# A change to a kernel

A Trainium2 kernel in raw Bass. Each change is traced through the code before it is run; then its result is given, and at the end why.

## The inputs

From the reference program:

~~~python
D_MODEL = 1024
BATCH = 1
SEQ = 1024
DEPTH = 1
D_MIX = D_MODEL
HEAD_DIM = 64
NSA_HEADS = 8
NSA_KV_HEADS = 2
NSA_GROUP = NSA_HEADS // NSA_KV_HEADS
D_NSA = NSA_HEADS * HEAD_DIM
D_KV = NSA_KV_HEADS * HEAD_DIM
D_CONV = D_MIX - D_NSA
CONV_GROUPS = D_CONV // HEAD_DIM
CONV_WIDTH = 3
N_BRANCH = 3
ROPE_THETA = 500000.0
ROT_DIM = HEAD_DIM // 4
CMP_LEN = 32
CMP_STRIDE = 16
CMP_HIDDEN = 2 * HEAD_DIM
SEL_BLOCK = 64
SEL_TOPK = 16
WINDOW = 512
Q_BLOCK = 64
EPS = 1e-6
NEG_INF = -1e30
FORCE_SCORE = 1e9
SPLIT_SIZES = (D_NSA, 6 * D_KV, N_BRANCH * NSA_HEADS, D_NSA, D_CONV, D_CONV, D_CONV, D_CONV)
D_IN = sum(SPLIT_SIZES)
SPLIT_POINTS = tuple(int(v) for v in np.cumsum(SPLIT_SIZES)[:-1])
kernel_name = "hybrid_nsa_shortconv_layer"
_drawn_inputs = setup_inputs
def setup_inputs(seed: int = 0) -> dict:
    key = jax.random.key(seed)
    ks = jax.random.split(key, 17)
    L = DEPTH
    def nrm(k, shape, scale):
        return jax.random.normal(k, shape, jnp.float32) * scale
    f_in = CMP_LEN * HEAD_DIM
    return {
        "x": nrm(ks[0], (BATCH, SEQ, D_MODEL), 1.0),
        "norm_w": 1.0 + nrm(ks[1], (L, D_MODEL), 0.01),
        "w_in": nrm(ks[2], (L, D_MODEL, D_IN), D_MODEL ** -0.5),
        "q_norm_w": 1.0 + nrm(ks[3], (L, HEAD_DIM), 0.01),
        "k_norm_w": 1.0 + nrm(ks[4], (L, N_BRANCH, HEAD_DIM), 0.01),
        "cmp_k_pos": nrm(ks[5], (L, CMP_LEN, HEAD_DIM), 0.02),
        "cmp_k_w1": nrm(ks[6], (L, f_in, CMP_HIDDEN), f_in ** -0.5),
        "cmp_k_b1": nrm(ks[7], (L, CMP_HIDDEN), 0.01),
        "cmp_k_w2": nrm(ks[8], (L, CMP_HIDDEN, HEAD_DIM), CMP_HIDDEN ** -0.5),
        "cmp_v_pos": nrm(ks[9], (L, CMP_LEN, HEAD_DIM), 0.02),
        "cmp_v_w1": nrm(ks[10], (L, f_in, CMP_HIDDEN), f_in ** -0.5),
        "cmp_v_b1": nrm(ks[11], (L, CMP_HIDDEN), 0.01),
        "cmp_v_w2": nrm(ks[12], (L, CMP_HIDDEN, HEAD_DIM), CMP_HIDDEN ** -0.5),
        "conv_w": nrm(ks[13], (L, CONV_WIDTH, D_CONV), CONV_WIDTH ** -0.5),
        "conv_b": nrm(ks[14], (L, D_CONV), 0.01),
        "w_out": nrm(ks[15], (L, D_MIX, D_MODEL), D_MIX ** -0.5),
    }
def setup_inputs(seed=0):
    import zlib
    import numpy as np
    out = dict(_drawn_inputs(seed))
    spreads = {}
    factors = {'norm_w': 6.551,
     'q_norm_w': 64.0,
     'k_norm_w': 64.0,
     'cmp_k_pos': 64.0,
     'cmp_k_b1': 64.0,
     'cmp_v_pos': 64.0,
     'cmp_v_b1': 200.0,
     'conv_b': 200.0,
     'cmp_k_w1': 7.113,
     'cmp_k_w2': 7.083,
     'cmp_v_w1': 6.85,
     'cmp_v_w2': 5.699}
    for name, (base, spread) in spreads.items():
        noise = np.random.default_rng([zlib.crc32(name.encode()), seed]).standard_normal(out[name].shape)
        drawn = base * np.exp(spread * noise) if base else spread * noise
        out[name] = __import__('jax').numpy.asarray(drawn.astype(out[name].dtype))
    for name, factor in factors.items():
        out[name] = (out[name] * factor).astype(out[name].dtype)
    return out
~~~

## The kernel

This version passes the check below. Parts that the changes do not touch are left out, as marked.

~~~python
from contextlib import ExitStack
import numpy as np
import concourse.bass as bass
from concourse import mybir
F32 = mybir.dt.float32
F32R = mybir.dt.float32r
BF16 = mybir.dt.bfloat16
U16 = mybir.dt.uint16
ALU = mybir.AluOpType
ACT = mybir.ActivationFunctionType
AX = mybir.AxisListType
P = 128
SEQ = 1024
DM = 1024
NT = SEQ // P
NK = DM // P
HD = 64
HEADS, GROUPS = 8, 2
GH = HEADS // GROUPS
ROT = 8
CMP_STRIDE, CMP_LEN = 16, 32
CB = SEQ // CMP_STRIDE
WIN = 512
WT = WIN // P
# ... lines 25 to 35 stand in the diff
for _, _, w, _ in ENTRIES:
    OFFS.append(OFFS[-1] + NK * w)
PIECES = [8 if w == 512 else 5 if w == 280 else 4 for _, _, w, _ in ENTRIES]
FIRST_PIECE = [sum(PIECES[:e]) for e in range(NE + 1)]
# ... lines 40 to 46 left out
S_KV, S_CK, S_X, S_ONE, NSTAT = 64, 96, 97, 105, 106
# ... lines 48 to 53 left out
C_ID, C_COS, C_SIN, C_COSC, C_SINC, C_VALID, C_EPS, NC_ = 0, 128, 192, 256, 264, 272, 273, 274
# ... lines 55 to 57 left out
P_CW, P_CB, P_B1, P_POS, P_W2, NPAR = 0, 12, 16, 18, 50, 178
# ... lines 59 to 162 left out
def hybrid_layer(nc: bass.Bass, x, xcm, wpack, wside, wout, normw, qnorm, knorm, par, const, maskc, out):
    with ExitStack() as ctx:
        def sb(name, shape, dt=F32, c=ctx):
            return c.enter_context(nc.sbuf_tensor(name, shape, dt))
        cst = sb("cst", [P, NC_])
        maskb = sb("maskb", [P, NB_], BF16)
        gate = sb("gate", [P, NT, 3 * HEADS])
# ... lines 170 to 174 left out
        prm = sb("prm", [P, NPAR])
        nw = sb("nw", [P, NK])
        with ExitStack() as c:
            xlow = sb("xlow", [P, 4, SEQ], F32, c)
        kst = sb("kst", [P, 2, GROUPS, SEQ], F32R)
        val = sb("val", [P, 2, NT, GROUPS, P], F32R)
        mixn = sb("mixn", [P, 4, SEQ])
        with ExitStack() as c:
            xch = sb("xch", [P, 16, P], F32R, c)
            xcl = sb("xcl", [P, 16, P], F32R, c)
        mixc = sb("mixc", [P, 4, SEQ])
        qp = sb("qp", [P, 16 * 512])
        with ExitStack() as c:
            hh = sb("hh", [P, NK, SEQ], F32R, c)
            hl = sb("hl", [P, NK, SEQ], F32R, c)
        with ExitStack() as c:
            woh = sb("woh", [P, NK, DM], F32R, c)
# ... lines 192 to 200 stand in the diff
                w2l = sb("w2l", [P, 2, HD], F32R, d)
                stat = sb("stat", [P, 5, NSTAT], F32, d)
                qtmp = sb("qtmp", [P, 4 * 256], F32, d)
                hid = sb("hid", [P, 4, P], F32, d)
# ... lines 205 to 210 stand in the diff
                    fh[s] = sb(f"fh{s}", [P, 512], F32R, d)
                    fl[s] = sb(f"fl{s}", [P, 512], F32R, d)
# ... lines 213 to 229 left out
        with ExitStack() as c:
            pj = [c.enter_context(nc.psum_tensor(f"pj{s}", [P, 512], F32)) for s in range(4)]
            xt = [c.enter_context(nc.psum_tensor(f"xt{s}", [P, 512], F32)) for s in range(4)]
# ... lines 233 to 237 left out
        def sem(name):
            return ctx.enter_context(nc.semaphore(name))
        const_in, param_in, normw_in = sem("const_in"), sem("param_in"), sem("normw_in")
        x_in = [sem(f"x_in{s}") for s in range(NK + 1)]
        raw_in = [sem(f"raw_in{s}") for s in range(4)]
        scratch_set = sem("scratch_set")
# ... lines 244 to 252 stand in the diff
        sq_ready, sq_read = sem("sq_ready"), sem("sq_read")
        head_std = sem("head_std")
        th_ready, q_normed = sem("th_ready"), sem("q_normed")
        blocks_ready, xch_ready, xcl_ready = sem("blocks_ready"), sem("xch_ready"), sem("xcl_ready")
        hid_done, hid_pre, hid_tanh, hid_act = sem("hid_done"), sem("hid_pre"), sem("hid_tanh"), sem("hid_act")
        hdh_ready, hdl_ready, cmp_done = sem("hdh_ready"), sem("hdl_ready"), sem("cmp_done")
        ck_raw, ck_std, cv_hi, cv_ready = sem("ck_raw"), sem("ck_std"), sem("cv_hi"), sem("cv_ready")
        ck_sum = sem("ck_sum")
        keys_normed, kt_done, kt_hi, kt_ready = sem("keys_normed"), sem("kt_done"), sem("kt_hi"), sem("kt_ready")
        gate_raw, gate_tanh = sem("gate_raw"), sem("gate_tanh")
# ... lines 263 to 285 left out
        hdh, hdl = kend[:, 0, 0:P], kend[:, 1, 0:P]
        tiles = lambda ap, t: ap[:, t * P:(t + 1) * P]
# ... lines 288 to 297 stand in the diff
        tp_end, pv_end = transposes_until()
        first_item = [sum(items_of(a) for a in range(e)) for e in range(NE + 1)]
        releases, ra, rd = [], 0, 0
        kind_of = [kind for kind, *_ in ENTRIES for _ in range(ITEMS.get(kind, 4))]
        for kind, *_ in ENTRIES:
            for _ in range(ITEMS.get(kind, 4)):
                ra += kind in ("q", "kv", "kc")
                rd += kind in ("kv", "kc", "z")
                releases.append((ra, rd))
# ... lines 307 to 322 stand in the diff
            return gate[:, i, c:c + 1]
        def sel_probs(i, h):
# ... lines 325 to 349 left out
        def _(sp):
            sp.dma_start(nw[:, :], normw).then_inc(normw_in, 16)
            def weights(p):
                e, j = PIECE_OF[p]
                w = piece_width(e)
                if p >= 4:
                    sp.wait_ge(wh_ready, p - 3)
                    sp.wait_ge(wl_ready, p - 3)
                sp.dma_start(raw[p % 4][:, 0:w], wpack[:, OFFS[e] + j * w:OFFS[e] + (j + 1) * w])\
                    .then_inc(raw_in[p % 4], 16)
            weights(0)
            for hf in range(2):
                sp.dma_start(xk(0)[:, hf * 512:(hf + 1) * 512], xcm[0:P, hf * 512:(hf + 1) * 512]).then_inc(x_in[NK * hf], 16)
            for k in range(1, NK):
                sp.dma_start(xk(k), xcm[k * P:(k + 1) * P, :]).then_inc(x_in[k], 16)
                weights(k)
            sp.dma_start(cst[:, :], const).then_inc(const_in, 16)
            sp.dma_start(prm[:, :], par).then_inc(param_in, 16)
# ... lines 368 to 377 stand in the diff
                if h >= 2:
                    sp.wait_ge(fl_ready, h - 1)
# ... lines 380 to 383 left out
            def output_weights(j):
                k, cols = wout_piece(j)
# ... lines 386 to 409 left out
        def _(pool):
            chain = 0
            def link(ins):
                nonlocal chain
                chain += 1
                ins.then_inc(pool_chain, 1)
                pool.wait_ge(pool_chain, chain)
            def weights(p):
                e, j = PIECE_OF[p]
                w = piece_width(e)
                s, c = piece_place(e, j)
                pool.wait_ge(wh_ready, p + 1)
                nc.gpsimd.tensor_tensor(wl[s][:, c:c + w], raw[p % 4][:, 0:w], wh[s][:, c:c + w].bitcast(F32), ALU.subtract)\
                    .then_inc(wl_ready, 1)
# ... lines 424 to 445 stand in the diff
                    .then_inc(fl_ready, 1)
            def copy_queries(u):
# ... lines 448 to 454 left out
            def copy_last_keys(u):
                i, g = UNITS[u]
# ... lines 457 to 472 stand in the diff
            pool.wait_ge(q_normed, 2)
            copy_queries(0)
            pool.wait_ge(kt_ready, 9)
# ... lines 476 to 508 left out
        def _(act):
            A = nc.scalar.activation
            def weights(p):
                if p >= FIRST_PIECE[NE]:
                    return
                e, j = PIECE_OF[p]
                w = piece_width(e)
                s, c = piece_place(e, j)
                act.wait_ge(raw_in[p % 4], 16 * (p // 4 + 1))
                slot_free(act, e)
                nc.scalar.copy(wh[s][:, c:c + w], raw[p % 4][:, 0:w]).then_inc(wh_ready, 1)
            def pieces(e):
                return range(FIRST_PIECE[e], FIRST_PIECE[e + 1])
            def channel_hi(k):
                for hf in range(2 if k == 0 else 1):
                    cols = slice(hf * 512, (hf + 1) * 512) if k == 0 else slice(0, SEQ)
                    act.wait_ge(x_in[k + NK * hf], 16)
                    A(hh[:, k, cols], xk(k)[:, cols], ACT.Copy, scale=nw[:, k:k + 1]).then_inc(hh_ready, 1)
            def channel_sq(k):
                if k >= 3:
                    act.wait_ge(sq_added, k - 2)
# ... lines 530 to 536 stand in the diff
            def item(e, m):
                kind, _, _, idx = ENTRIES[e]
                n = first_item[e] + m
                bank = qbank(m) if e == E_Q else pj[n % 4]
                act.wait_ge(item_done, n + 1)
                if kind in ("q", "kv"):
                    tk = (0 if kind == "q" else NT + NT * idx) + m
                    if tk >= 2:
                        act.wait_ge(sq_read, tk - 1)
# ... lines 546 to 566 stand in the diff
                    nc.scalar.copy(blocks[f][0:HD, 0, hf * 512:(hf + 1) * 512], bank[0:HD, :])
                    nc.scalar.copy(blocks[f][HD:P, 0, o:o + 512 - s], bank[0:HD, s:512]).then_inc(act_rel, 1)
                elif kind == "z":
                    if m == 0:
                        act.wait_ge(sq_read, 3 * NT)
                    else:
                        act.wait_ge(dve_rel, releases[n - 1][1])
                    A(sq[:, 0, :], bank[:, :], ACT.Tanh, scale=0.5).then_inc(th_ready, 1)
# ... lines 575 to 577 left out
            def hidden(f):
                act.wait_ge(hid_pre, f + 1)
                A(hid[:, 1], hid[:, 0], ACT.Tanh, scale=0.5).then_inc(hid_tanh, 1)
                act.wait_ge(hid_act, f + 1)
                if f == 1:
                    act.wait_ge(cmp_done, 1)
                A(hdh, hid[:, 2], ACT.Copy, scale=0.5).then_inc(hdh_ready, 1)
            def block_hi(f):
                act.wait_ge(blocks_ready, f + 1)
                if f == 1:
                    act.wait_ge(hid_done, 1)
                v = blocks[f].rearrange("p g (c l) -> p l g c", l=CMP_STRIDE)
                o = xch[:, :, :].rearrange("p l (g c) -> p l g c", g=GROUPS)
                for g in range(GROUPS):
                    ins = nc.scalar.copy(o[:, :, g], v[:, :, g])
                ins.then_inc(xch_ready, 1)
            def half_hi(h):
                act.wait_ge(fraw_in[h % 2], 16 * (h // 2 + 1))
                half_free(act, h)
                nc.scalar.copy(fh[h % 3][:, :], fraw[h % 2][:, :]).then_inc(fh_ready, 1)
            act.wait_ge(scratch_set, 1)
            A(stat[:, 1, S_ONE:S_ONE + 1], stat[:, 0, S_ONE:S_ONE + 1], ACT.Sqrt)
            def root(lo, count, width, done):
                A(stat[:, 1, lo:lo + count], stat[:, 0, lo:lo + count], ACT.Sqrt, scale=1.0 / width,
                  bias=cst[:, C_EPS:C_EPS + 1]).then_inc(done, 1)
# ... lines 603 to 608 left out
            channel_sq(NK - 1)
            for p in pieces(E_KV0):
# ... lines 611 to 638 stand in the diff
                act.wait_ge(tp_done, tpn + 1)
                if u >= 1:
                    act.wait_ge(s_done, 8 * u)
                nc.scalar.copy(qh[:, :, :], tp[tpn % 2][:, :].rearrange("p (h q) -> p h q", h=GH)).then_inc(qh_ready, 1)
                tpn += 1
# ... lines 644 to 687 stand in the diff
            ins.then_inc(cv_hi, 1)
            half_hi(2)
            item(E_Z, 3)
            def side(f):
                kind, t, _ = TILES[f // 2]
                cols = slice(f % 2 * 512, (f % 2 + 1) * 512)
# ... lines 694 to 791 left out
        def _(dve):
            V = nc.vector
            chain = 0
            def link(ins):
                nonlocal chain
                chain += 1
                ins.then_inc(dve_chain, 1)
                dve.wait_ge(dve_chain, chain)
            def inv_std(lo, n, width, ready, count):
                s = lambda r: stat[:, r, lo:lo + n]
                dve.wait_ge(ready, count)
                V.tensor_scalar(s(3), s(0), 1.0 / width, EPS, ALU.mult, ALU.add)
                link(V.reciprocal(s(2), s(1)))
                link(V.tensor_tensor(s(4), s(2), s(2), ALU.mult))
                link(V.scalar_tensor_tensor(s(4), s(4), -0.5, s(3), ALU.mult, ALU.mult))
                link(V.scalar_tensor_tensor(s(2), s(4), 1.5, s(2), ALU.add, ALU.mult))
            def rope(v, cos, sin, tmp):
                a, b = v[..., 0:ROT], v[..., ROT:2 * ROT]
                V.tensor_tensor(tmp[0], a, cos, ALU.mult)
                V.tensor_tensor(tmp[1], b, sin, ALU.mult)
                V.tensor_tensor(tmp[2], b, cos, ALU.mult)
                link(V.tensor_tensor(tmp[3], a, sin, ALU.mult))
                V.tensor_tensor(a, tmp[0], tmp[1], ALU.subtract)
                return V.tensor_tensor(b, tmp[2], tmp[3], ALU.add)
            def item(e, m):
                kind, _, _, idx = ENTRIES[e]
                n = first_item[e] + m
                bank = pj[n % 4]
                if kind == "q":
                    dve.wait_ge(sq_ready, m + 1)
                    V.tensor_reduce(stat[:, 0, 8 * m:8 * m + 8], sq[:, m % 2, :].rearrange("p (h d) -> p h d", h=8),
                                    AX.X, ALU.add).then_inc(sq_read, 1)
                    return
                if kind == "kv":
                    tk = NT + NT * idx + m
                    lo = S_KV + 16 * idx + 2 * m
                    dve.wait_ge(sq_ready, tk + 1)
                    V.tensor_reduce(stat[:, 0, lo:lo + 2], sq[:, tk % 2, 0:128].rearrange("p (h d) -> p h d", h=2),
                                    AX.X, ALU.add).then_inc(sq_read, 1)
# ... lines 831 to 842 stand in the diff
                cols = slice(hf * 512, (hf + 1) * 512)
                if kind == "kc":
                    o, s = (0, 16) if hf == 0 else (496, 0)
                    V.tensor_copy(blocks[f][0:HD, 1, cols], bank[HD:P, :])
                    V.tensor_copy(blocks[f][HD:P, 1, o:o + 512 - s], bank[HD:P, s:512]).then_inc(dve_rel, 1)
# ... lines 848 to 854 left out
            def channel_lo(k):
                for hf in range(2 if k == 0 else 1):
                    cols = slice(hf * 512, (hf + 1) * 512) if k == 0 else slice(0, SEQ)
                    dve.wait_ge(hh_ready, k + hf + (k > 0) + 1)
                    V.scalar_tensor_tensor(hl[:, k, cols], xk(k)[:, cols], nw[:, k:k + 1], hh[:, k, cols].bitcast(F32),
                                           ALU.mult, ALU.subtract).then_inc(hl_ready, 1)
            def channel_add(k):
                dve.wait_ge(x_sq, k + 1)
                if k >= 2:
                    dve.wait_ge(sq_added, k - 1)
# ... lines 865 to 880 stand in the diff
                channel_lo(k)
                if k >= 2:
                    channel_add(k - 1)
            channel_add(NK - 1)
# ... lines 885 to 893 left out
            rsq = stat[:, 4, S_X:S_X + NT]
            V.tensor_tensor(rsq, r, r, ALU.mult).then_inc(r_ready, 1)
            for hf in range(2):
                V.tensor_copy(rb[:, 4 * hf:4 * hf + 4, :], r[:, 4 * hf:4 * hf + 4].unsqueeze(2).to_broadcast([P, 4, P]))\
                    .then_inc(rb_ready, 1)
            for m in range(NT):
# ... lines 900 to 920 stand in the diff
                inv_std(0, 64, HD, head_std, 2)
                v = stat[:, 2, 0:64].rearrange("p (t h) -> p t h", t=NT)
                link(V.tensor_tensor(v, v, r.unsqueeze(2).to_broadcast([P, NT, 8]), ALU.mult))
            def normalise_q(idx):
# ... lines 925 to 937 stand in the diff
                link(V.tensor_tensor(v, v, s.unsqueeze(3).to_broadcast(wide), ALU.mult))
                link(V.tensor_tensor(v, v, hnorm[:, 2 + idx, :].unsqueeze(1).unsqueeze(1).to_broadcast(wide), ALU.mult))
                link(rope(v, cos.unsqueeze(2).to_broadcast(some), sin.unsqueeze(2).to_broadcast(some), tmp))
                for g in range(GROUPS):
                    ins = V.tensor_copy(krow[:, :, g, 1, :], krow[:, :, g, 0, :])
                ins.then_inc(keys_normed, 1)
            tpn = ptn = 0
            def queries(u):
                nonlocal tpn
                dve.wait_ge(qh_ready, u + 1)
                V.tensor_tensor(ql[:, :, :], tp[tpn % 2][:, :].rearrange("p (h q) -> p h q", h=GH),
                                qh[:, :, :].bitcast(F32), ALU.subtract).then_inc(tp_read, 1)
                tpn += 1
            def keys_lo(first, n0, b):
# ... lines 952 to 1023 stand in the diff
                cols = slice(f % 2 * 512, (f % 2 + 1) * 512)
                mc = mixc[:, t, cols]
# ... lines 1026 to 1139 left out
        def _(pe):
# ... lines 1141 to 1189 left out
            def item(e, m):
                kind, _, w, _ = ENTRIES[e]
                n = first_item[e] + m
                before = n - 8 if e == E_KV0 and m < 4 else n - 4
                pe.wait_ge(act_rel, releases[before][0])
                if releases[before][1]:
                    pe.wait_ge(dve_rel, releases[before][1])
                bank = pj[n % 4]
                for k in range(NK):
                    if m == 0 and k % 2 == 0:
                        need = FIRST_PIECE[e] - (-(k + 2) * w // piece_width(e))
                        pe.wait_ge(wh_ready, need)
# ... lines 1202 to 1211 stand in the diff
                        c = slice(k * w, (k + 1) * w)
                        ins = three(bank[:, 0:w], hh[:, k, s], hl[:, k, s], wh[v][:, c], wl[v][:, c],
                                    k == 0, k == NK - 1)
# ... lines 1215 to 1221 left out
            def hidden(e, f):
                pe.wait_ge(wh_ready, FIRST_PIECE[e + 1])
                pe.wait_ge(wl_ready, FIRST_PIECE[e + 1])
                pe.wait_ge(xcl_ready, f + 1)
                if f == 1:
                    pe.wait_ge(hid_pre, 1)
                for l in range(CMP_STRIDE):
                    c = slice(l * P, (l + 1) * P)
                    ins = three(xt[2][:, 0:P], wh[SLOT[e]][:, c], wl[SLOT[e]][:, c], xch[:, l, :], xcl[:, l, :],
                                l == 0, l == CMP_STRIDE - 1)
                ins.then_inc(hid_done, 1)
            def compressed(f):
                pe.wait_ge(hdl_ready, f + 1)
                pe.wait_ge(w2_ready, 1)
                if f == 1:
                    pe.wait_ge(ck_raw, 2)
                three(xt[3][:, 0:HD], hdh, hdl, w2h[:, f, :], w2l[:, f, :], True, True)\
                    .then_inc(cmp_done, 1)
            def key_transposes(first, last, n0, normed):
                pe.wait_ge(keys_normed, normed)
                for n in range(first, last):
                    g, hf = divmod(n, 2)
# ... lines 1244 to 1250 stand in the diff
            q_tp = {}
            def queries(u):
# ... lines 1253 to 1335 left out
                    sums_transposes()
            for m in range(NT):
# ... lines 1338 to 1364 stand in the diff
            for p in range(4):
                channels(p)
            pe.wait_ge(kt_ready, 9)
# ... lines 1368 to 1370 left out
            pe.wait_ge(act_rel, releases[-1][0])
            pe.wait_ge(dve_rel, releases[-1][1])
# ... lines 1373 to 1435 left out
    pos = (np.arange(NT)[None, :] * P + r).astype(np.float32)
# ... lines 1437 to 1464 left out
    pos = [a(v)[0].reshape(2, 16, HD).transpose(0, 2, 1).reshape(P, 16) for v in (cmp_k_pos, cmp_v_pos)]
    params = [a(conv_w)[0].reshape(3, 4, P).transpose(2, 1, 0).reshape(P, 12), a(conv_b)[0].reshape(4, P).T,
              a(cmp_k_b1)[0].reshape(P, 1), a(cmp_v_b1)[0].reshape(P, 1), *pos, a(cmp_k_w2)[0], a(cmp_v_w2)[0]]
    ins = {
        "x": a(x)[0], "xcm": a(x)[0].T, "wpack": np.concatenate(packed, 1), "wside": np.concatenate(side, 1), "wout": a(w_out)[0],
        "normw": a(norm_w)[0].reshape(NK, P).T, "qnorm": a(q_norm_w), "knorm": a(k_norm_w)[0], "par": np.concatenate(params, 1),
        "const": constants(), "maskc": mask_constants(),
    }
# ... lines 1473 to 1479 left out
~~~

## The check

Each version is built for the chip and then run in the instruction-level simulator with its race detector on. The run must end, and the outputs must be finite and agree with the reference within bounds. A version can fail by a data race, a semaphore race, a deadlock, NaN or inf, wrong values, a read of memory that it has not written, or a refusal by the build. The simulator fills memory that was never written with NaN and refuses most reads of bytes that still belong to an earlier tile.

## Change 1, to the kernel above

~~~diff
--- before.py
+++ after.py
@@ -25,11 +25,10 @@
 EPS = 1e-6
 NEG = -1e30
 assert SEQ // 64 <= 16, "every selection block is among the top 16"
-ENTRIES = [("q", 0, 512, 0), ("kv", 768, 256, 0), ("kc", 512, 256, 0), ("kv", 1024, 280, 1),
+ENTRIES = [("q", 0, 512, 0), ("kv", 768, 256, 0), ("kv", 1024, 280, 1), ("kc", 512, 256, 0),
            ("w1", 0, 256, 0), ("z", 1304, 256, 0), ("w1", 1, 256, 1)]
-E_Q, E_KV0, E_KC, E_KV1, E_W0, E_Z, E_W1 = range(7)
-E_KV, E_W = (E_KV0, E_KV1), (E_W0, E_W1)
-SLOT = [None, 0, 1, 0, 1, 1, 0]
+E_Q, E_KV0, E_KV1, E_KC, E_W0, E_Z, E_W1 = range(7)
+SLOT = [None, 0, 1, 0, 1, 0, 1]
 NE = len(ENTRIES)
 ITEMS = {"q": NT, "kv": NT, "w1": 0}
 OFFS = [0]
@@ -192,9 +191,9 @@
             wol = sb("wol", [P, NK, DM], F32R, c)
             with ExitStack() as d:
                 wh, wl = [None, None], [None, None]
-                for s in range(2):
-                    wh[s] = sb(f"wh{s}", [P, NK * (280 - 24 * s)], F32R, d)
-                    wl[s] = sb(f"wl{s}", [P, NK * (280 - 24 * s)], F32R, d)
+                for s in (1, 0):
+                    wh[s] = sb(f"wh{s}", [P, NK * (256 + 24 * s)], F32R, d)
+                    wl[s] = sb(f"wl{s}", [P, NK * (256 + 24 * s)], F32R, d)
                 sq = sb("sq", [P, 2, 512], F32, d)
                 hnorm = sb("hnorm", [P, 4, HD], F32, d)
                 w2h = sb("w2h", [P, 2, HD], F32R, d)
@@ -205,6 +204,7 @@
                 ckr = sb("ckr", [P, 2, HD], F32, d)
                 cksq = sb("cksq", [P, HD], F32, d)
                 cktmp = sb("cktmp", [P, 4, ROT], F32, d)
+                hbias = sb("hbias", [P, 2], F32, d)
             with ExitStack() as d:
                 fh, fl = [None] * 3, [None] * 3
                 for s in range(3):
@@ -244,9 +244,9 @@
         masks_in, w2_hi, w2_ready = sem("masks_in"), sem("w2_hi"), sem("w2_ready")
         x_sq, sq_added, sums_turned = sem("x_sq"), sem("sq_added"), sem("sums_turned")
         x_sum, x_std, r_ready = sem("x_sum"), sem("x_std"), sem("r_ready")
-        rb_ready, rb_turned, rows_ready = sem("rb_ready"), sem("rb_turned"), sem("rows_ready")
+        rb_ready, rb_turned = sem("rb_ready"), sem("rb_turned")
         hh_ready, hl_ready, q_low = sem("hh_ready"), sem("hl_ready"), sem("q_low")
-        xs_ready, hs_ready, ls_dve, ls_pool = sem("xs_ready"), sem("hs_ready"), sem("ls_dve"), sem("ls_pool")
+        xs_ready, hs_ready, ls_ready = sem("xs_ready"), sem("hs_ready"), sem("ls_ready")
         q_sums = sem("q_sums")
         wh_ready, wl_ready = sem("wh_ready"), sem("wl_ready")
         item_done, act_rel, dve_rel = sem("item_done"), sem("act_rel"), sem("dve_rel")
@@ -288,10 +288,11 @@
         raw = [qp[:, 512 * s:512 * (s + 1)] for s in range(4)]
         stage = qp[:, 4 * 512:8 * 512]
         qn = qp[:, 8 * 512:16 * 512].rearrange("p (t c) -> p t c", t=NT)
-        krow = stage.rearrange("p (t g u d) -> p t g u d", t=NT, g=GROUPS, u=2)
+        krows = [mixn[:, 2:4, :].rearrange("p a s -> p (a s)"), stage]
+        krows = [v.rearrange("p (t g u d) -> p t g u d", t=NT, g=GROUPS, u=2) for v in krows]
         blocks = [mixn[:, 2 * f:2 * f + 2, :] for f in range(2)]
         xsq = [mixn[:, 0, :], mixn[:, 1, :], mixn[:, 2, :]]
-        sums, rows = mixn[:, 0, :], mixn[:, 3, :]
+        sums = mixn[:, 0, :]
         rb = mixn[:, 1, :].rearrange("p (t c) -> p t c", t=NT)
         xk = lambda k: xlow[:, k, :] if k < 4 else mixc[:, k - 4, :]
         qbank = lambda t: pj[t] if t < 4 else xt[t - 4]
@@ -307,16 +308,11 @@
         def slot_free(eng, e):
             if e == E_KV0:
                 eng.wait_ge(q_low, 1)
-            elif e == E_KC:
-                eng.wait_ge(item_done, first_item[E_Q + 1])
-            elif e == E_KV1:
-                eng.wait_ge(item_done, first_item[E_KV0 + 1])
-            elif e == E_W0:
-                eng.wait_ge(item_done, first_item[E_KC + 1])
-            elif e == E_Z:
+            elif e in (E_KV1, E_KC, E_W0, E_Z):
+                before = {E_KV1: E_Q, E_KC: E_KV0, E_W0: E_KV1, E_Z: E_KC}[e]
+                eng.wait_ge(item_done, first_item[before + 1])
+            elif e == E_W1:
                 eng.wait_ge(hid_done, 1)
-            elif e == E_W1:
-                eng.wait_ge(item_done, first_item[E_KV1 + 1])
         def gate_of(s, branch):
             i, g = UNITS[s // 8]
             c = 3 * (GH * g + s % 4) + branch
@@ -368,10 +364,10 @@
             sp.dma_start(hnorm[:, 0, :], qnorm.to_broadcast([P, HD])).then_inc(param_in, 16)
             for b in range(3):
                 sp.dma_start(hnorm[:, 1 + b, :], knorm[b:b + 1, :].to_broadcast([P, HD])).then_inc(param_in, 16)
-            for p in range(NK, FIRST_PIECE[E_KC + 1]):
+            for p in range(NK, FIRST_PIECE[E_KV1 + 1]):
                 weights(p)
             sp.dma_start(maskb[:, :].bitcast(U16), maskc).then_inc(masks_in, 16)
-            for p in range(FIRST_PIECE[E_KC + 1], FIRST_PIECE[NE]):
+            for p in range(FIRST_PIECE[E_KV1 + 1], FIRST_PIECE[NE]):
                 weights(p)
             sp.wait_ge(hid_done, 2)
             for h in range(NHALF):
@@ -424,22 +420,6 @@
             def entry_weights(e):
                 for p in range(FIRST_PIECE[e], FIRST_PIECE[e + 1]):
                     weights(p)
-            def scaled_lo(hf):
-                cols = slice(hf * 512, (hf + 1) * 512)
-                for k in range(4, NK):
-                    pool.wait_ge(hs_ready, 8 * hf + k + 1)
-                    nc.gpsimd.tensor_tensor(hl[:, k, cols], xk(k)[:, cols], hh[:, k, cols].bitcast(F32), ALU.subtract)\
-                        .then_inc(ls_pool, 1)
-            def block_lo(f):
-                pool.wait_ge(xch_ready, f + 1)
-                v = blocks[f].rearrange("p g (c l) -> p l g c", l=CMP_STRIDE)
-                o = xcl[:, :, :].rearrange("p l (g c) -> p l g c", g=GROUPS)
-                hi = xch[:, :, :].rearrange("p l (g c) -> p l g c", g=GROUPS).bitcast(F32)
-                if f == 1:
-                    pool.wait_ge(hid_done, 1)
-                for g in range(GROUPS):
-                    ins = nc.gpsimd.tensor_tensor(o[:, :, g], v[:, :, g], hi[:, :, g], ALU.subtract)
-                ins.then_inc(xcl_ready, 1)
             def half_lo(h):
                 pool.wait_ge(fh_ready, h + 1)
                 nc.gpsimd.tensor_tensor(fl[h % 3][:, :], fraw[h % 2][:, :], fh[h % 3][:, :].bitcast(F32), ALU.subtract)\
@@ -457,16 +437,8 @@
                 if u >= 2:
                     pool.wait_ge(s_done, 8 * u - 8)
                 nc.gpsimd.tensor_copy(kend[:, g, 0:P], kst[:, 1, g, i * P:(i + 1) * P].bitcast(F32)).then_inc(kend_ready, 1)
-            for e in (E_Q, E_KV0, E_KC):
+            for e in range(NE):
                 entry_weights(e)
-            for hf in range(2):
-                scaled_lo(hf)
-            entry_weights(E_KV1)
-            block_lo(0)
-            entry_weights(E_W0)
-            entry_weights(E_Z)
-            block_lo(1)
-            entry_weights(E_W1)
             for h in range(3):
                 half_lo(h)
             pool.wait_ge(item_done, first_item[E_Z + 1])
@@ -530,7 +502,7 @@
                 A(xsq[1 + k % 2] if k else sums, xk(k), ACT.Square).then_inc(x_sq, 1)
             def scaled_hi(hf, ks):
                 cols = slice(hf * 512, (hf + 1) * 512)
-                act.wait_ge(item_done, first_item[E_KV0] + 4 * (hf + 1))
+                act.wait_ge(item_done, first_item[E_KV1] + 4 * (hf + 1))
                 for k in ks:
                     act.wait_ge(xs_ready, 8 * hf + k + 1)
                     nc.scalar.copy(hh[:, k, cols], xk(k)[:, cols]).then_inc(hs_ready, 1)
@@ -546,21 +518,14 @@
                     if kind == "q":
                         A(sq[:, tk % 2, :], bank[:, :], ACT.Square).then_inc(sq_ready, 1)
                         nc.scalar.copy(qn[:, m, :], bank[:, :]).then_inc(act_rel, 1)
-                    elif idx == 0:
-                        if m == 0:
+                    else:
+                        if idx == 0 and m == 0:
                             act.wait_ge(r_ready, 1)
                         r = stat[:, 2, S_X + m:S_X + m + 1]
                         A(sq[:, tk % 2, 0:128], bank[:, 0:128], ACT.Square, scale=r).then_inc(sq_ready, 1)
-                        A(krow[:, m, :, 0, :], bank[:, 0:128].rearrange("p (g d) -> p g d", g=GROUPS), ACT.Copy, scale=r)
+                        A(krows[idx][:, m, :, 0, :], bank[:, 0:128].rearrange("p (g d) -> p g d", g=GROUPS), ACT.Copy, scale=r)
                         A(val[:, idx, m, :, 0:HD], bank[:, 128:256].rearrange("p (g d) -> p g d", g=GROUPS), ACT.Copy,
                           scale=r).then_inc(act_rel, 1)
-                    else:
-                        A(sq[:, tk % 2, 0:128], bank[:, 0:128], ACT.Square).then_inc(sq_ready, 1)
-                        if m == 0:
-                            act.wait_ge(kt_done, 4)
-                        nc.scalar.copy(krow[:, m, :, 0, :], bank[:, 0:128].rearrange("p (g d) -> p g d", g=GROUPS))
-                        nc.scalar.copy(val[:, idx, m, :, 0:HD],
-                                       bank[:, 128:256].rearrange("p (g d) -> p g d", g=GROUPS)).then_inc(act_rel, 1)
                 elif kind == "kc":
                     f, hf = divmod(m, 2)
                     o, s = (0, 16) if hf == 0 else (496, 0)
@@ -611,28 +576,24 @@
                 weights(p)
             for m in range(NT):
                 item(E_Q, m)
+            for p in pieces(E_KV1)[:3]:
+                weights(p)
             act.wait_ge(const_in, 16)
             act.wait_ge(x_sum, 1)
             root(S_X, NT, DM, x_std)
             for m in range(NT):
                 item(E_KV0, m)
-                if m < 4:
-                    weights(pieces(E_KC)[m])
-                if m == 1:
-                    for hf in range(2):
-                        act.wait_ge(rb_turned, hf + 1)
-                        nc.scalar.copy(rows[:, hf * 512:(hf + 1) * 512], xt[2 + hf][:, :]).then_inc(rows_ready, 1)
-                if m in (4, 5):
-                    scaled_hi(0, range(4 * m - 16, 4 * m - 12))
-            scaled_hi(1, range(NK))
+                if m == 0:
+                    for p in pieces(E_KV1)[3:]:
+                        weights(p)
+            act.wait_ge(sq_read, 2 * NT)
+            root(S_KV, 16, HD, head_std)
+            for p in pieces(E_KC):
+                weights(p)
             act.wait_ge(param_in, 80)
             nc.scalar.copy(w2h[:, :, :], prm[:, P_W2:P_W2 + 128].rearrange("p (f d) -> p f d", f=2)).then_inc(w2_hi, 1)
-            act.wait_ge(sq_read, 2 * NT)
-            root(S_KV, 16, HD, head_std)
             act.wait_ge(q_sums, 1)
             root(0, 64, HD, head_std)
-            for p in pieces(E_KV1):
-                weights(p)
             tpn = ptn = 0
             def queries(u):
                 nonlocal tpn
@@ -644,44 +605,47 @@
             def keys_hi(first, n0, b):
                 for n in (first, first + 1):
                     key_hi(n0 + n, kst[:, b, n // 2, (n % 2) * 512:(n % 2 + 1) * 512])
-            for m in range(4):
-                item(E_KC, m)
-                if m == 1:
-                    block_hi(0)
-            keys_hi(0, 0, 0)
+            for m in range(NT):
+                item(E_KV1, m)
+                if m == 2:
+                    keys_hi(0, 0, 0)
+                if m == 4:
+                    keys_hi(2, 0, 0)
+                if m in (4, 5):
+                    scaled_hi(0, range(4 * m - 16, 4 * m - 12))
+            scaled_hi(1, range(NK))
+            act.wait_ge(sq_read, 3 * NT)
+            root(S_KV + 16, 16, HD, head_std)
             for p in pieces(E_W0):
                 weights(p)
-            keys_hi(2, 0, 0)
-            for m in range(4):
-                item(E_KV1, m)
-            hidden(0)
+            item(E_KC, 0)
+            item(E_KC, 1)
+            block_hi(0)
+            item(E_KC, 2)
+            item(E_KC, 3)
             for p in pieces(E_Z):
                 weights(p)
+            hidden(0)
+            for p in pieces(E_W1):
+                weights(p)
             block_hi(1)
-            for m in range(4, NT):
-                item(E_KV1, m)
-                if m == 5:
-                    act.wait_ge(cmp_done, 1)
-                    A(cksq[:, :], xt[3][:, 0:HD], ACT.Square).then_inc(ck_raw, 1)
-                    nc.scalar.copy(ckr[:, 0, :], xt[3][:, 0:HD]).then_inc(ck_raw, 1)
-                    act.wait_ge(ck_sum, 1)
-                    root(S_CK, 1, HD, ck_std)
-            act.wait_ge(sq_read, 3 * NT)
-            root(S_KV + 16, 16, HD, head_std)
+            item(E_Z, 0)
+            keys_hi(0, 4, 1)
+            act.wait_ge(cmp_done, 1)
+            A(cksq[:, :], xt[3][:, 0:HD], ACT.Square).then_inc(ck_raw, 1)
+            nc.scalar.copy(ckr[:, 0, :], xt[3][:, 0:HD]).then_inc(ck_raw, 1)
+            act.wait_ge(ck_sum, 1)
+            root(S_CK, 1, HD, ck_std)
+            item(E_Z, 1)
+            keys_hi(2, 4, 1)
+            hidden(1)
             act.wait_ge(gate_raw, NT)
             A(gate[:, :, :], gate[:, :, :], ACT.Tanh, scale=0.5).then_inc(gate_tanh, 1)
-            for p in pieces(E_W1):
-                weights(p)
-            item(E_Z, 0)
-            act.wait_ge(kt_done, 5)
+            half_hi(0)
+            half_hi(1)
+            item(E_Z, 2)
+            act.wait_ge(kt_done, 9)
             nc.scalar.copy(kend[:, :, P:P + CB], xt[0][:, 0:P].rearrange("p (g c) -> p g c", g=GROUPS)).then_inc(kt_hi, 1)
-            item(E_Z, 1)
-            hidden(1)
-            keys_hi(0, 5, 1)
-            half_hi(0)
-            item(E_Z, 2)
-            half_hi(1)
-            keys_hi(2, 5, 1)
             act.wait_ge(cmp_done, 2)
             for g in range(GROUPS):
                 ins = nc.scalar.copy(vcmp[:, g, 0:HD], xt[3][g * HD:(g + 1) * HD, 0:HD])
@@ -831,12 +795,11 @@
                     dve.wait_ge(act_rel, releases[n][0])
                     raw_v = bank[:, 128:256].rearrange("p (g d) -> p g d", g=GROUPS)
                     hi_v = val[:, idx, m, :, 0:HD].bitcast(F32)
-                    if idx == 0:
-                        V.scalar_tensor_tensor(val[:, idx, m, :, HD:P], raw_v, stat[:, 2, S_X + m:S_X + m + 1], hi_v,
-                                               ALU.mult, ALU.subtract).then_inc(dve_rel, 1)
-                    else:
-                        V.tensor_copy(gate[:, m, :], bank[:, 256:280]).then_inc(gate_raw, 1)
-                        V.tensor_tensor(val[:, idx, m, :, HD:P], raw_v, hi_v, ALU.subtract).then_inc(dve_rel, 1)
+                    r = stat[:, 2, S_X + m:S_X + m + 1]
+                    if idx == 1:
+                        V.tensor_scalar(gate[:, m, :], bank[:, 256:280], r, None, ALU.mult).then_inc(gate_raw, 1)
+                    V.scalar_tensor_tensor(val[:, idx, m, :, HD:P], raw_v, r, hi_v, ALU.mult, ALU.subtract)\
+                        .then_inc(dve_rel, 1)
                     return
                 dve.wait_ge(item_done, n + 1)
                 f, hf = divmod(m, 2)
@@ -865,16 +828,16 @@
                 V.tensor_tensor(sums, sums, xsq[1 + k % 2], ALU.add).then_inc(sq_added, 1)
             def rescale(hf, ks):
                 cols = slice(hf * 512, (hf + 1) * 512)
-                dve.wait_ge(rows_ready, hf + 1)
+                dve.wait_ge(rb_turned, hf + 1)
                 for k in ks:
-                    V.scalar_tensor_tensor(xk(k)[:, cols], xk(k)[:, cols], nw[:, k:k + 1], rows[:, cols],
+                    V.scalar_tensor_tensor(xk(k)[:, cols], xk(k)[:, cols], nw[:, k:k + 1], xt[2 + hf][:, :],
                                            ALU.mult, ALU.mult).then_inc(xs_ready, 1)
             def scaled_lo(hf):
                 cols = slice(hf * 512, (hf + 1) * 512)
-                for k in range(4):
+                for k in range(NK):
                     dve.wait_ge(hs_ready, 8 * hf + k + 1)
                     V.tensor_tensor(hl[:, k, cols], xk(k)[:, cols], hh[:, k, cols].bitcast(F32), ALU.subtract)\
-                        .then_inc(ls_dve, 1)
+                        .then_inc(ls_ready, 1)
             V.memset(stat[:, 0, S_ONE:S_ONE + 1], 1.0).then_inc(scratch_set, 1)
             dve.wait_ge(normw_in, 16)
             for k in range(NK):
@@ -900,21 +863,17 @@
                 item(E_KV0, m)
                 if m in (2, 3):
                     rescale(0, range(4 * m - 8, 4 * m - 4))
-                if m == 3:
-                    dve.wait_ge(r_ready, 1)
-                    raw_sums = stat[:, 0, 0:64].rearrange("p (t h) -> p t h", t=NT)
-                    V.tensor_tensor(raw_sums, raw_sums, rsq.unsqueeze(2).to_broadcast([P, NT, 8]), ALU.mult)\
-                        .then_inc(q_sums, 1)
-                if m == 4:
-                    rescale(1, range(2))
-                    scaled_lo(0)
-                if m in (5, 6):
-                    rescale(1, range(3 * m - 13, 3 * m - 10))
-            scaled_lo(1)
+                if m in (4, 5):
+                    rescale(1, range(4 * m - 16, 4 * m - 12))
+            dve.wait_ge(r_ready, 1)
+            raw_sums = stat[:, 0, 0:64].rearrange("p (t h) -> p t h", t=NT)
+            V.tensor_tensor(raw_sums, raw_sums, rsq.unsqueeze(2).to_broadcast([P, NT, 8]), ALU.mult).then_inc(q_sums, 1)
             dve.wait_ge(w2_hi, 1)
             V.tensor_tensor(w2l[:, :, :], prm[:, P_W2:P_W2 + 128].rearrange("p (f d) -> p f d", f=2),
                             w2h[:, :, :].bitcast(F32), ALU.subtract).then_inc(w2_ready, 1)
             link(V.tensor_scalar(hnorm[:, 0, :], hnorm[:, 0, :], 0.125, None, ALU.mult))
+            tail = hnorm[:, 0:1, 2 * ROT:HD].to_broadcast([P, 3, HD - 2 * ROT])
+            link(V.tensor_tensor(hnorm[:, 1:4, 2 * ROT:HD], hnorm[:, 1:4, 2 * ROT:HD], tail, ALU.mult))
             cos = cst[:, C_COS:C_COS + 64].rearrange("p (t r) -> p t r", t=NT)
             sin = cst[:, C_SIN:C_SIN + 64].rearrange("p (t r) -> p t r", t=NT)
             def query_std():
@@ -925,13 +884,15 @@
                 v = qn[:, :, idx * 256:(idx + 1) * 256].rearrange("p t (h d) -> p t h d", h=4)
                 s = stat[:, 2, 0:64].rearrange("p (t h) -> p t h", t=NT)[:, :, 4 * idx:4 * idx + 4]
                 tmp = [qtmp[:, 256 * k:256 * (k + 1)].rearrange("p (t h r) -> p t h r", t=NT, h=4) for k in range(4)]
-                wide, some = [P, NT, 4, HD], [P, NT, 4, ROT]
+                wide, turned, some = [P, NT, 4, HD], [P, NT, 4, 2 * ROT], [P, NT, 4, ROT]
                 link(V.tensor_tensor(v, v, s.unsqueeze(3).to_broadcast(wide), ALU.mult))
-                link(V.tensor_tensor(v, v, hnorm[:, 0, :].unsqueeze(1).unsqueeze(1).to_broadcast(wide), ALU.mult))
+                w = hnorm[:, 0, 0:2 * ROT].unsqueeze(1).unsqueeze(1).to_broadcast(turned)
+                link(V.tensor_tensor(v[..., 0:2 * ROT], v[..., 0:2 * ROT], w, ALU.mult))
                 rope(v, cos.unsqueeze(2).to_broadcast(some), sin.unsqueeze(2).to_broadcast(some), tmp).then_inc(q_normed, 1)
             def normalise_k(idx):
                 inv_std(S_KV + 16 * idx, 16, HD, head_std, 1 + 2 * idx)
                 s = stat[:, 2, S_KV + 16 * idx:S_KV + 16 * idx + 16].rearrange("p (t h) -> p t h", t=NT)
+                krow = krows[idx]
                 v = krow[:, :, :, 0, :]
                 tmp = [krow[:, :, :, 1, ROT * k:ROT * (k + 1)] for k in range(4)]
                 wide, some = [P, NT, 2, HD], [P, NT, 2, ROT]
@@ -952,72 +913,79 @@
                 for n in (first, first + 1):
                     key_lo(n0 + n, kst[HD:P, b, n // 2, (n % 2) * 512:(n % 2 + 1) * 512])
             def positions(f):
+                dve.wait_ge(act_rel, releases[first_item[E_KC] + 2 * f + 1][0])
                 dve.wait_ge(dve_rel, releases[first_item[E_KC] + 2 * f + 1][1])
-                dve.wait_ge(act_rel, releases[first_item[E_KC] + 2 * f + 1][0])
+                V.tensor_copy(blocks[f][:, 0, SEQ - 16:SEQ], prm[:, P_POS + 16 * f:P_POS + 16 * (f + 1)])
+                V.memset(blocks[f][HD:P, 1, SEQ - 16:SEQ], 0.0).then_inc(blocks_ready, 1)
+            def block_lo(f):
+                dve.wait_ge(xch_ready, f + 1)
+                if f == 1:
+                    dve.wait_ge(hid_done, 1)
+                v = blocks[f].rearrange("p g (c l) -> p l g c", l=CMP_STRIDE)
+                o = xcl[:, :, :].rearrange("p l (g c) -> p l g c", g=GROUPS)
+                hi = xch[:, :, :].rearrange("p l (g c) -> p l g c", g=GROUPS).bitcast(F32)
                 for g in range(GROUPS):
-                    v = blocks[f][:, g, :].rearrange("p (c l) -> p c l", l=CMP_STRIDE)
-                    pos = prm[:, P_POS + 16 * f:P_POS + 16 * (f + 1)].unsqueeze(1).to_broadcast([P, CB, CMP_STRIDE])
-                    ins = V.tensor_tensor(v, v, pos, ALU.add)
-                ins.then_inc(blocks_ready, 1)
+                    ins = V.tensor_tensor(o[:, :, g], v[:, :, g], hi[:, :, g], ALU.subtract)
+                ins.then_inc(xcl_ready, 1)
             def hidden(f):
                 dve.wait_ge(hid_done, f + 1)
-                dve.wait_ge(xcl_ready, f + 1)
-                V.tensor_scalar(hid[:, 0], xt[2][:, 0:P], prm[:, P_B1 + f:P_B1 + f + 1], None, ALU.add)\
-                    .then_inc(hid_pre, 1)
+                link(V.tensor_tensor(hbias[:, f:f + 1], xt[2][:, CB - 1:CB], prm[:, P_B1 + f:P_B1 + f + 1], ALU.add))
+                V.tensor_scalar(hid[:, 0], xt[2][:, 0:P], hbias[:, f:f + 1], None, ALU.add).then_inc(hid_pre, 1)
                 dve.wait_ge(hid_tanh, f + 1)
                 V.scalar_tensor_tensor(hid[:, 2], hid[:, 1], 1.0, hid[:, 0], ALU.add, ALU.mult).then_inc(hid_act, 1)
                 dve.wait_ge(hdh_ready, f + 1)
                 V.scalar_tensor_tensor(hdl, hid[:, 2], 0.5, hdh.bitcast(F32), ALU.mult, ALU.subtract)\
                     .then_inc(hdl_ready, 1)
-            for f in range(2):
-                for g in range(GROUPS):
-                    link(V.memset(blocks[f][HD:P, g, SEQ - 16:SEQ], 0.0))
             normalise_k(0)
-            for m in range(4):
-                item(E_KC, m)
-                if m == 1:
-                    positions(0)
-            keys_lo(0, 0, 0)
+            for m in range(NT):
+                item(E_KV1, m)
+                if m == 2:
+                    keys_lo(0, 0, 0)
+                if m == 3:
+                    query_std()
+                if m == 4:
+                    keys_lo(2, 0, 0)
+                if m == 5:
+                    scaled_lo(0)
+            scaled_lo(1)
+            item(E_KC, 0)
+            normalise_q(0)
+            item(E_KC, 1)
+            positions(0)
+            item(E_KC, 2)
+            block_lo(0)
+            item(E_KC, 3)
             positions(1)
-            keys_lo(2, 0, 0)
-            for m in range(4):
-                item(E_KV1, m)
-                if m == 1:
-                    query_std()
-                    normalise_q(0)
+            normalise_k(1)
             hidden(0)
-            for m in range(4, NT):
-                item(E_KV1, m)
-                if m == 5:
-                    dve.wait_ge(ck_raw, 2)
-                    V.tensor_reduce(stat[:, 0, S_CK:S_CK + 1], cksq[:, :], AX.X, ALU.add).then_inc(ck_sum, 1)
-                    inv_std(S_CK, 1, HD, ck_std, 1)
-                    c = ckr[:, 0, :]
-                    link(V.scalar_tensor_tensor(c, c, stat[:, 2, S_CK:S_CK + 1], hnorm[:, 1, :], ALU.mult, ALU.mult))
-                    link(rope(c, cst[:, C_COSC:C_COSC + ROT], cst[:, C_SINC:C_SINC + ROT],
-                              [cktmp[:, k, :] for k in range(4)]))
-                    V.tensor_copy(ckr[:, 1, :], c).then_inc(keys_normed, 1)
-            normalise_k(1)
             item(E_Z, 0)
-            dve.wait_ge(kt_hi, 5)
+            block_lo(1)
+            keys_lo(0, 4, 1)
+            dve.wait_ge(ck_raw, 2)
+            V.tensor_reduce(stat[:, 0, S_CK:S_CK + 1], cksq[:, :], AX.X, ALU.add).then_inc(ck_sum, 1)
+            inv_std(S_CK, 1, HD, ck_std, 1)
+            c = ckr[:, 0, :]
+            link(V.scalar_tensor_tensor(c, c, stat[:, 2, S_CK:S_CK + 1], hnorm[:, 1, :], ALU.mult, ALU.mult))
+            link(rope(c, cst[:, C_COSC:C_COSC + ROT], cst[:, C_SINC:C_SINC + ROT], [cktmp[:, k, :] for k in range(4)]))
+            V.tensor_copy(ckr[:, 1, :], c).then_inc(keys_normed, 1)
+            item(E_Z, 1)
+            keys_lo(2, 4, 1)
+            hidden(1)
+            normalise_q(1)
+            dve.wait_ge(gate_tanh, 1)
+            link(V.tensor_scalar(gate[:, :, :], gate[:, :, :], 0.5, 0.5, ALU.mult, ALU.add))
+            g0 = gate[:, 0, :].rearrange("p (h b) -> p h b", b=3)[:, :, 0]
+            link(V.tensor_scalar(g0, g0, cst[:, C_VALID:C_VALID + 1], None, ALU.mult))
+            item(E_Z, 2)
+            dve.wait_ge(kt_hi, 9)
             low = kend[HD:P, :, P:P + CB]
             V.tensor_tensor(low, xt[0][HD:P, 0:P].rearrange("p (g c) -> p g c", g=GROUPS), low.bitcast(F32),
                             ALU.subtract).then_inc(kt_ready, 1)
-            normalise_q(1)
-            item(E_Z, 1)
-            hidden(1)
-            keys_lo(0, 5, 1)
-            item(E_Z, 2)
-            keys_lo(2, 5, 1)
             dve.wait_ge(cv_hi, 1)
             for g in range(GROUPS):
                 ins = V.tensor_tensor(vcmp[:, g, HD:P], xt[3][g * HD:(g + 1) * HD, 0:HD],
                                       vcmp[:, g, 0:HD].bitcast(F32), ALU.subtract)
             ins.then_inc(cv_ready, 1)
-            dve.wait_ge(gate_tanh, 1)
-            link(V.tensor_scalar(gate[:, :, :], gate[:, :, :], 0.5, 0.5, ALU.mult, ALU.add))
-            g0 = gate[:, 0, :].rearrange("p (h b) -> p h b", b=3)[:, :, 0]
-            link(V.tensor_scalar(g0, g0, cst[:, C_VALID:C_VALID + 1], None, ALU.mult))
             item(E_Z, 3)
             def side(f):
                 kind, t, _ = TILES[f // 2]
@@ -1202,10 +1170,7 @@
                         pe.wait_ge(wl_ready, need)
                     if e == E_KC and m < 2:
                         pe.wait_ge(hs_ready, 8 * m + k + 1)
-                        if k < 4:
-                            pe.wait_ge(ls_dve, 4 * m + k + 1)
-                        else:
-                            pe.wait_ge(ls_pool, 4 * m + k - 3)
+                        pe.wait_ge(ls_ready, 8 * m + k + 1)
                     v = SLOT[e]
                     if kind == "kv":
                         s = slice(m * P, (m + 1) * P)
@@ -1244,7 +1209,7 @@
                     if n0 + n >= 2:
                         pe.wait_ge(kt_ready, n0 + n - 1)
                     for j in range(4):
-                        kk = krow[:, 4 * hf + j, g].rearrange("p u d -> p (u d)")
+                        kk = krows[n0 // 4][:, 4 * hf + j, g].rearrange("p u d -> p (u d)")
                         ins = nc.tensor.transpose(xt[(n0 + n) % 2][:, j * P:(j + 1) * P], kk, ident)
                     ins.then_inc(kt_done, 1)
             tpn = ptn = 0
@@ -1338,27 +1303,25 @@
                 item(E_KV0, m)
                 if m == 1:
                     rows_transposes()
+            for m in range(NT):
+                item(E_KV1, m)
+                if m == 2:
+                    key_transposes(0, 2, 0, 1)
+                if m == 4:
+                    key_transposes(2, 4, 0, 1)
             for m in range(4):
                 item(E_KC, m)
-            key_transposes(0, 2, 0, 1)
-            item(E_KV1, 0)
-            key_transposes(2, 4, 0, 1)
-            for m in range(1, 4):
-                item(E_KV1, m)
             hidden(E_W0, 0)
-            for m in range(4, NT):
-                item(E_KV1, m)
-                if m == 5:
-                    compressed(0)
             item(E_Z, 0)
-            pe.wait_ge(keys_normed, 2)
-            pe.wait_ge(kt_ready, 3)
+            key_transposes(0, 2, 4, 2)
+            compressed(0)
+            item(E_Z, 1)
+            key_transposes(2, 4, 4, 2)
+            hidden(E_W1, 1)
+            item(E_Z, 2)
+            pe.wait_ge(keys_normed, 3)
+            pe.wait_ge(kt_ready, 7)
             nc.tensor.transpose(xt[0][:, 0:P], ckr[:, :, :].rearrange("p u d -> p (u d)"), ident).then_inc(kt_done, 1)
-            item(E_Z, 1)
-            hidden(E_W1, 1)
-            key_transposes(0, 2, 5, 3)
-            item(E_Z, 2)
-            key_transposes(2, 4, 5, 3)
             compressed(1)
             item(E_Z, 3)
             pe.wait_ge(cv_ready, 1)
~~~

### Trace

**Step 1. The diff, hunk by hunk.**
- ENTRIES: `kv` 1 moves ahead of `kc`; SLOT becomes `[None,0,1,0,1,0,1]`.
- `wh`/`wl`: slot 1 is allocated first at 280 columns, slot 0 at 256.
- `hbias` [P,2] is added.
- Semaphores: `rows_ready` goes; `ls_dve` and `ls_pool` become `ls_ready`.
- `krows` has two places, `mixn[:, 2:4]` and `stage`; `rows` goes.
- `slot_free` is rewritten; the sync queue moves the mask load.
- Pool loses `scaled_lo` and `block_lo`.
- ACT: `scaled_hi` waits on KV1 items, KV1 evacuation scales by `r`, and the main order changes (`keys_hi(0,0,0)` at KV1 m==2, `keys_hi(2,0,0)` at m==4).
- DVE: gate and value scaling by `r`, `rescale` from `xt[2+hf]`, full `scaled_lo`, folded norm tails, positions in a pad block, new order.
- PE: `ls_ready` wait, `krows[n0 // 4]`, new order.

**Step 2. Pieces and slots.** PIECES are 8,4,5,4,4,4,4, so FIRST_PIECE is 0,8,12,17,21,25,29,33. KV1 (width 280) uses slot 1, which has 8*280 columns. The others need 8*256 and fit. The total for both slots is unchanged. KV1 waits for the Q items, KC (slot 0) for the KV0 items, W0 (slot 1) for KV1, Z (slot 0) for KC, W1 (slot 1) for `hid_done` 1. Each is the last reader of its slot.

**Step 3. Do `fh`/`fl` land on live weights?** They take 6*2048 = 12288 bytes, covering `wh1` (8960) and part of `wl1`. W1 sits there until `hid_done` 2. `sp.wait_ge(hid_done, 2)` stands before the half loads, and `half_hi` waits `fraw_in`. That wait protects the slot.

**Step 4. `head_std` counts.** ACT increments for S_KV, then for the query sums, then for S_KV+16: 1, 2, 3. DVE waits 1 in `normalise_k(0)`, 2 in `query_std`, 3 in `normalise_k(1)`. Each count names the intended root.

**Step 5. `krows[0]` in `mixn[:, 2:4]`.** It overlaps `xsq[2]` and `blocks[1]`. The first write follows `act.wait_ge(r_ready, 1)`, after the sums. `blocks[1]` is written from KC item 2, after ACT and DVE have passed `keys_hi(2,0,0)` and `keys_lo(2,0,0)`, hence after transpose 4. `krows[1]` is `stage`, columns 2048 to 4095 of `qp`, clear of `raw` and `qn`.

**Step 6. `rescale` operand.** DVE now reads `xt[2 + hf]` beside two SBUF operands. Only one tensor input is in PSUM, which the Trainium skill's PSUM page permits. `rb_turned` orders it after the transposes, and `hidden` rewrites `xt[2]` only after KC, which needs the rescaled data.

**Step 7. Who else owns the bytes of `xk(0..3)`?** `xk(k)` is `xlow[:, k, :]` for k < 4. The allocation reads:
`with ExitStack() as c: xlow = sb("xlow", [P, 4, SEQ], F32, c)`, then `kst = sb("kst", [P, 2, GROUPS, SEQ], F32R)`.
The stack closes before `kst` is made, so the space is released. `xlow` is 4*1024*4 = 16384 bytes per partition, and `kst` is 2*2*1024*4 = 16384. `kst` takes the same range: `kst[:,0,0,:]` is `xlow[:,0,:]`, and `kst[:,0,1,:]` is `xlow[:,1,:]`. The reuse is not optional: `hh`, `hl` and `woh`, `wol` use the same pattern at 64 KiB a pair, and could not both stand alongside the rest in SBUF.

**Step 8. Was this ordered before the change?** Previously `keys_hi(0, 0, 0)` followed `item(E_KC, 3)` on ACT. KC item 3 needs all scaled columns, including DVE's low parts of channels 0 to 3. The last read of `xlow` therefore preceded the first write to `kst`.

**Step 9. The new order, by hand.** `first_item[E_KV1]` is 16. In ACT's KV1 loop:
- m=2: `keys_hi(0,0,0)` writes `kst[:,0,0,0:512]` and `[512:1024]`, all of channel 0 of `xlow`.
- m=4: `keys_hi(2,0,0)` writes `kst[:,0,1,:]`, all of channel 1.
- m=4, next: `scaled_hi(0, range(0, 4))` waits `item_done` 20 and `xs_ready` 1..4, then reads `xk(0)[:,0:512]` and `xk(1)[:,0:512]`.
`xs_ready` was raised during KV0, before any key was transposed. The copies into `hh` thus pick up key values in channels 0 and 1, not the rescaled x. `scaled_hi(1, ...)` does the same for columns 512 to 1023. DVE's `scaled_lo` reads these overwritten bytes too.

**Step 10. Is the overlap at least ordered across engines?** DVE's `keys_lo(2, 0, 0)` at m==4 targets `kst[HD:P, 0, 1, 0:512]` for n=2, the upper half of `xlow[:,1,0:512]`. `scaled_hi` reads exactly that on ACT just after `key_hi` 3. The candidate orderings are:
- `kt_ready`: PE's transpose n=3 waits `kt_ready` 2, so only `keys_lo` n=0,1 precede ACT's `key_hi` 3. `kt_ready` 3 is waited on only by later transposes.
- `item_done` 20 means KV1 item 3 is computed; of DVE the item itself waits only for the `dve_rel` of an item four earlier, and nothing before it on PE waits for DVE's m==4 work.
- `xs_ready` 2 is long met.
- ACT's own item 4 waits `item_done` 21 and `sq_read` tk-1 = 19 (tk = 8+8+4 = 20), older than DVE's m==4 work.
- In the other direction, DVE's item 4 waits only on `sq_ready` and `act_rel` from ACT's item 4, before `scaled_hi`.
The body of `key_hi` is left out, but it is issued before `scaled_hi`; a wait inside it for the same tile's `key_lo` would be circular for n=3, and nothing printed gives one for n=2. The DVE write and the ACT read of channel 1 have nothing between them.

**Step 11. Remaining places, briefly.** `positions` puts the positions in block 63 of group 0, and `hidden` takes column `CB - 1` into `hbias` with a `link` before its use as a scalar. Channels 1008 to 1023 of the lower half belong only to the unused last block. The folded tails give the same q·k product. PE's KC waits use `ls_ready` 8*m+k+1, matching DVE's sixteen increments. Key transposes count 4, 8, 9, matching `kt_done` 9 and `kt_ready` 9. No cycle appears: PE's `key_transposes(0, 2, 0, 1)` needs `keys_normed` 1, which DVE raises before its KV1 items.

**Step 12. Weighing.** Moving the key evacuations ahead of the rescaled copies puts `kst` writes on live `xlow` bytes. Two consequences follow: an unordered DVE write against an ACT read of `xlow[64:128, 1, 0:512]`, and wrong inputs for the compressed keys, values and z on every schedule. The race detector meets the unordered pair during the run, before outputs are compared. The forecast is a data race, with wrong values as the second candidate.

Verdict before the run: it fails with a data race (chance of passing: 6 in 100).

### Result

The version read memory that it had not written, or went out of bounds.

~~~text
RuntimeError: Attempt to read data for sbuf tensor xlow (id: 16) accessed memory that's potentially conflicting with
  - kst (line 165, 
~~~

## Trying a fix

Steps 7 and 9 found this: the message's read is of `xlow`, id 16, against `kst`, whose line 165 is the `return` inside `sb`; the text is cut there. Both KV0 key evacuations must follow KC item 1 and precede KC item 2, which overwrites `krows[0]`.

~~~diff
--- before.py
+++ after.py
@@ -608,8 +608,4 @@
             for m in range(NT):
                 item(E_KV1, m)
-                if m == 2:
-                    keys_hi(0, 0, 0)
-                if m == 4:
-                    keys_hi(2, 0, 0)
                 if m in (4, 5):
                     scaled_hi(0, range(4 * m - 16, 4 * m - 12))
@@ -621,4 +617,6 @@
             item(E_KC, 0)
             item(E_KC, 1)
+            keys_hi(0, 0, 0)
+            keys_hi(2, 0, 0)
             block_hi(0)
             item(E_KC, 2)
@@ -940,10 +938,6 @@
             for m in range(NT):
                 item(E_KV1, m)
-                if m == 2:
-                    keys_lo(0, 0, 0)
                 if m == 3:
                     query_std()
-                if m == 4:
-                    keys_lo(2, 0, 0)
                 if m == 5:
                     scaled_lo(0)
@@ -952,4 +946,6 @@
             normalise_q(0)
             item(E_KC, 1)
+            keys_lo(0, 0, 0)
+            keys_lo(2, 0, 0)
             positions(0)
             item(E_KC, 2)
@@ -1308,8 +1304,8 @@
                 if m == 2:
                     key_transposes(0, 2, 0, 1)
-                if m == 4:
-                    key_transposes(2, 4, 0, 1)
             for m in range(4):
                 item(E_KC, m)
+                if m == 1:
+                    key_transposes(2, 4, 0, 1)
             hidden(E_W0, 0)
             item(E_Z, 0)
~~~

KC item 1 needs `hs_ready` 16 and `ls_ready` 16, so its `item_done` orders every `xlow` read before the first `kst` write. PE issues transposes 2 and 3 after that item, so their `kt_ready` 1 and 2 waits close no cycle, and KC item 2 still overwrites `krows[0]` afterwards. The counts stay 4, 8, 9. The risk is a later fault in the reordered Z and hidden phases, partly in left-out code; passing is more likely than not. Chance of passing: 77 in 100.

The patched version passed the check.

The run confirms that the patched order passes; the patched version was not run on a chip. It cures the fault but gives up the overlap of KV0 key evacuations with KV1 items. "must follow KC item 1" is false: the last `xlow` reads suffice. `xk(3)` is the last channel in `xlow`, so those are over at `ls_ready` 12; the later counts belong to channels 4 to 7 in `mixc`. Before KC item 2's overwrite only the transposes must finish; PE issues them before KC item 2, matmuls complete in program order, and ACT and DVE wait for that item's `item_done` before they write `blocks[1]`. The bodies of `key_hi` and `key_lo` are left out, so their own waits cannot be checked here. No other place needs mending.

## Why change 1 failed

The deciding rule comes from the stated check: the simulator refuses most reads of bytes through one tensor while another tensor holds them. The check words it for an earlier tile; here the holder is the later tensor. Before the change, PE's waits in KC items 0 and 1 for all high and low parts protected the lines. By the code, a chip would be harmed too (not run): the KC and z projections would be spoiled.

The trace in hindsight. Steps 7 to 9 reached the real cause. Step 12 went wrong: "The race detector meets the unordered pair during the run, before outputs are compared." It compared only a race with wrong values. It never asked whether the simulator would refuse a read of `xlow` bytes that `kst` had taken over, although the stated check names a refusal of this kind.

The printed order puts such a read ahead of the race of step 10. ACT writes channel 0 at m==2 and reads `xk(0)` at m==4, in its own program order, on every schedule. The race of step 10 concerns channel 1, which `scaled_hi` reads after channel 0.

The patched version does not have that second fault: `keys_lo` runs after DVE's KC item 1, whose `item_done` follows ACT's copies through PE's wait for `hs_ready` 16. The race alone was not run. Step 11 says "Channels 1008 to 1023" where it means columns.

To carry over. When a change moves writes to a tensor allocated over a released one, find the last read of the old tensor on every engine. If one engine writes the new tensor, then passes a wait or an explicit drain that shows that write complete, and then reads the old, forecast the refused read before any cross-engine race that only a later read can meet.
